# A change to a kernel

A Trainium2 kernel in Tile for eight cores. Each change is traced through the code before it is run; then its result is given, and at the end why.

## The inputs

From the reference program:

~~~python
D_MODEL = 1024
BATCH = 1
SEQ = 128
DEPTH = 1
DEC_BATCH = 1
DEC_SEQ = 1024
PAST_LEN = 128
GRID_W = 64
N_DIR = 2
N_DN_HEADS = 8
DN_HEAD_DIM = 128
D_DN = N_DN_HEADS * DN_HEAD_DIM
D_RG = 1024
N_RG_BLOCKS = 8
RG_BLOCK = D_RG // N_RG_BLOCKS
D_MIX = D_DN + D_RG
CONV_W = 4
CONV_PAD_L = 2
CONV_PAD_R = CONV_W - 1 - CONV_PAD_L
CHUNK = 64
RG_C = 8.0
EPS = 1e-6
OFF_Z = 3 * D_DN
OFF_B = 4 * D_DN
OFF_A = OFF_B + N_DIR * N_DN_HEADS
OFF_RX = OFF_A + N_DIR * N_DN_HEADS
OFF_RG = OFF_RX + D_RG
D_IN = OFF_RG + D_RG
kernel_name = 'hybrid_deltanet_rglru_diffusion_step'
_drawn_inputs = setup_float32
def setup_float32(seed: int = 0) -> dict:
    key = jax.random.key(0)
    ks = jax.random.split(key, 23)
    f32 = jnp.float32
    nrm = lambda k, shape, s: s * jax.random.normal(k, shape, f32)
    L = DEPTH
    dt = jnp.exp(jax.random.uniform(ks[14], (L, N_DIR, N_DN_HEADS), f32, math.log(1e-3), math.log(1e-1)))
    u = jax.random.uniform(ks[22], (L, N_DIR, D_RG), f32, 0.9, 0.999)
    log_sig = jnp.log(u) / RG_C
    return {
        'x_prompt': nrm(ks[0], (BATCH, SEQ, D_MODEL), 1.0),
        'x_sample': nrm(ks[1], (DEC_BATCH, DEC_SEQ, D_MODEL), 1.0),
        'state_delta': nrm(ks[2], (DEC_BATCH, L, N_DIR, N_DN_HEADS, DN_HEAD_DIM, DN_HEAD_DIM), 0.3),
        'state_rglru': nrm(ks[3], (DEC_BATCH, L, N_DIR, D_RG), 0.5),
        'c': nrm(ks[4], (DEC_BATCH, D_MODEL), 1.0),
        'c_ctx': nrm(ks[5], (D_MODEL,), 1.0),
        'ada_w': nrm(ks[6], (L, D_MODEL, 3 * D_MODEL), D_MODEL ** -0.5),
        'ada_b': nrm(ks[7], (L, 3 * D_MODEL), 0.02),
        'pre_norm_w': 1.0 + nrm(ks[8], (L, D_MODEL), 0.02),
        'post_norm_w': 1.0 + nrm(ks[9], (L, D_MODEL), 0.02),
        'w_in': nrm(ks[10], (L, D_MODEL, D_IN), D_MODEL ** -0.5),
        'w_out': nrm(ks[11], (L, D_MIX, D_MODEL), D_MIX ** -0.5),
        'dn_conv_w': nrm(ks[12], (L, CONV_W, 3 * D_DN), CONV_W ** -0.5),
        'dn_a_log': jnp.log(jax.random.uniform(ks[13], (L, N_DIR, N_DN_HEADS), f32, 1.0, 16.0)),
        'dn_dt_bias': dt + jnp.log(-jnp.expm1(-dt)),
        'dn_norm_w': 1.0 + nrm(ks[15], (L, DN_HEAD_DIM), 0.02),
        'rg_conv_w': nrm(ks[16], (L, CONV_W, D_RG), CONV_W ** -0.5),
        'rg_conv_b': nrm(ks[17], (L, D_RG), 0.01),
        'rg_w_r': nrm(ks[18], (L, N_DIR, N_RG_BLOCKS, RG_BLOCK, RG_BLOCK), RG_BLOCK ** -0.5),
        'rg_b_r': nrm(ks[19], (L, N_DIR, D_RG), 0.01),
        'rg_w_i': nrm(ks[20], (L, N_DIR, N_RG_BLOCKS, RG_BLOCK, RG_BLOCK), RG_BLOCK ** -0.5),
        'rg_b_i': nrm(ks[21], (L, N_DIR, D_RG), 0.01),
        'rg_lam': log_sig - jnp.log(-jnp.expm1(log_sig)),
    }
def setup_float32(seed=0):
    import zlib
    import numpy as np
    out = dict(_drawn_inputs(seed))
    spreads = {}
    factors = {'state_delta': 4.599,
     'state_rglru': 5.957,
     'post_norm_w': 15.892,
     'dn_norm_w': 27.297,
     'rg_conv_b': 3.656,
     'rg_b_r': 44.057,
     'rg_b_i': 8.0}
    for name, (base, spread) in spreads.items():
        noise = np.random.default_rng([zlib.crc32(name.encode()), seed]).standard_normal(out[name].shape)
        drawn = base * np.exp(spread * noise) if base else spread * noise
        out[name] = __import__('jax').numpy.asarray(drawn.astype(out[name].dtype))
    for name, factor in factors.items():
        out[name] = (out[name] * factor).astype(out[name].dtype)
    return out
def setup_inputs():
    return {k: jnp.asarray(v).astype(jnp.bfloat16) for k, v in setup_float32(0).items()}
~~~

## The kernel

This version passes the check below. Parts that the changes do not touch are left out, as marked.

~~~python
import math
import ml_dtypes
import numpy as np
import concourse.bass as bass
from concourse import mybir
BF = mybir.dt.bfloat16
F32 = mybir.dt.float32
AF = mybir.ActivationFunctionType
ALU = mybir.AluOpType
C8 = ("core_a", "core_b", "hbm")
GROUPS = [list(range(8))]
EPS = 1e-6
LEVELS = (2, 4, 8, 16, 32, 64)
def input_shard_spec():
    return {
        "x_sample": (None, C8, None),
        "x_prompt": (None, C8, None),
        "state_delta": (None, None, None, C8, None, None),
        "state_rglru": (None, None, None, C8),
        "ada_w": (None, None, C8),
        "ada_b": (None, C8),
        "dn_a_log": (None, None, C8),
# ... lines 23 to 30 left out
    }
def _consts():
    i = np.arange(128)
    p, f = i[:, None], i[None, :]
# ... lines 35 to 59 left out
    return np.concatenate(arrs, 1).astype(ml_dtypes.bfloat16), off
def _pos():
    quarter = 256
    freqs = np.exp(-math.log(10000.0) * np.arange(quarter, dtype=np.float32) / quarter)
    ar = np.arange(16, dtype=np.float32)[:, None] * freqs[None]
    ac = np.arange(64, dtype=np.float32)[:, None] * freqs[None]
    row = np.concatenate([np.sin(ar), np.cos(ar)], 1)
    col = np.concatenate([np.sin(ac), np.cos(ac)], 1)
    rows = np.repeat(row, 64, 0).reshape(8, 128, 512).transpose(1, 0, 2)
    cols = np.concatenate([col, col], 0)
    return (np.ascontiguousarray(rows).astype(ml_dtypes.bfloat16), cols.astype(ml_dtypes.bfloat16))
def kernel(tc, ins, outs):
    nc = tc.nc
    V, S, G, T = nc.vector, nc.scalar, nc.gpsimd, nc.tensor
# ... lines 74 to 79 left out
    NCC = cnp.shape[1]
    from contextlib import ExitStack
    st = ExitStack()
    sb = st.enter_context(tc.sbuf_pool(name="sb", bufs=1))
    pm = st.enter_context(tc.psum_pool(name="pm", bufs=4))
    po = st.enter_context(tc.psum_pool(name="po", bufs=4))
    pos = [0]
    def alloc(name, shape, dt, at=None):
        size = int(np.prod(shape[1:])) * mybir.dt.size(dt)
        size = (size + 31) // 32 * 32
        if at is None:
            at = pos[0]
            pos[0] += size
        return sb.tile(shape, dt, name=name, offset=at)
    def ps(dt=F32, n=512):
        return pm.tile([128, n], dt, name="m", tag="m")
    def ts(dt=F32, n=512):
        return po.tile([128, n], dt, name="o", tag="o")
    e1 = pos[0]
    XG = [alloc("xg%d" % h, [128, 8, 576], BF) for h in range(2)]
    ADA = alloc("ada", [128, 8, 384], BF)
    PER = alloc("per", [128, 512], BF)
    PEC = alloc("pec", [128, 512], BF)
    XS = [alloc("xs%d" % h, [128, 4, 144], BF) for h in range(2)]
    pos[0] = e1 + 32768
    WO = alloc("wo", [128, 16, 1024], BF, at=e1)
    e2 = pos[0]
    HT = alloc("ht", [128, 8, 1152], BF)
    W = alloc("w", [128, 6, 8, 128], BF)
    WBA = alloc("wba", [128, 8, 32], BF)
    UW = alloc("uw", [128, 9, 2, 2, 128], BF, at=e2)
    AQ = alloc("aq", [128, 8, 4, 128], BF, at=e2 + 9216)
    AA = [alloc("aa%d" % d, [128, 1152], F32, at=e2 + 18432 + 4608 * d) for d in (0, 1)]
    e3 = pos[0]
    RAW = alloc("raw", [128, 4, 1158], BF)
    SQ = alloc("sq", [128, 2, 1152], BF)
    TR = [alloc("tr%d" % d, [128, 1152], F32, at=e3 + 4640 * d) for d in (0, 1)]
    TI = [alloc("ti%d" % d, [128, 1152], BF, at=e3 + 9280 + 2304 * d) for d in (0, 1)]
    RECV1 = alloc("recv1", [128, 8, 160], BF, at=e3)
    RECV2 = alloc("recv2", [128, 8, 128], BF, at=e3 + 2560)
    ID = alloc("id", [128, 128], BF)
    CN = alloc("cn", [128, NCC], BF)
    C = {n: CN[:, o:o + w] for n, (o, w) in coff.items()}
    C["ident"] = ID[:]
    CF = alloc("cf", [128, 5, 128], F32)
    KQ = alloc("kq", [128, 2, 1152], BF)
    VT = alloc("vt", [128, 1152], BF)
    ZS = alloc("zs", [128, 1152], BF)
    GS = alloc("gs", [128, 1152], BF)
    XF = alloc("xf", [128, 1152], BF)
    PA = alloc("pa", [32, 128], BF)
    PB = alloc("pb", [32, 128], BF)
    PC = alloc("pc", [4, 3, 128], BF)
    AB = alloc("ab", [1, 4], BF)
    X = alloc("x", [128, 1024], BF)
    XP = alloc("xp", [16, 1024], BF)
    WRI = alloc("wri", [128, 2, 2, 128], BF)
    ST = alloc("st", [128, 2, 9, 128], BF)
    r8 = "(k p) -> k p"
    Y_ = nc.sync
    poolord = tc.manual_schedule(engines={mybir.EngineType.Pool, mybir.EngineType.Activation, mybir.EngineType.PE,
                                          mybir.EngineType.SP})
    poolord.__enter__()
    S.dma_start(out=PEC[:], in_=pc_dram[:, :])
    Y_.dma_start(out=X[:], in_=ins["x_sample"][0])
    S.dma_start(out=ID[:], in_=c_dram[:, 0:128])
    Y_.dma_start(out=PER[:], in_=pr_dram[:, bass.ds(pid, 1), :].rearrange("p o c -> p (o c)"))
    G.dma_start(out=PA[0:8, :], in_=ins["c_ctx"][:].rearrange(r8, p=128))
    S.dma_start(out=PA[8:16, :], in_=ins["c"][0].rearrange(r8, p=128))
    Y_.dma_start(out=XP[:], in_=ins["x_prompt"][0])
    G.dma_start(out=PA[16:19, :], in_=ins["ada_b"][0].rearrange(r8, p=128))
    G.dma_start(out=PA[19:27, :], in_=ins["pre_norm_w"][0].rearrange(r8, p=128))
    Y_.dma_start(out=ADA[:], in_=ins["ada_w"][0].rearrange("(k p) c -> p k c", p=128))
    win = ins["w_in"][0]
    def wload(g):
        base = (1024, 0, 2048, 4128, 3072, 5152)[g]
        Y_.dma_start(out=W[:, g, :, :],
                     in_=win[:, base:base + 1024][:, bass.ds(pid * 128, 128)].rearrange("(k p) c -> p k c", p=128))
    Y_.dma_start(out=CN[:], in_=c_dram[:, :])
    Y_.dma_start(out=WBA[:], in_=win[:, 4096:4128].rearrange("(k p) c -> p k c", p=128))
    def loads1():
        Y_.dma_start(out=PC[:], in_=ins["dn_conv_w"][0].rearrange("t (g c) -> t g c", g=3)[:, :, bass.ds(pid * 128, 128)])
        Y_.dma_start(out=AB[:, 0:2], in_=ins["dn_a_log"][0].rearrange("d o -> o d"))
        Y_.dma_start(out=AB[:, 2:4], in_=ins["dn_dt_bias"][0].rearrange("d o -> o d"))
        Y_.dma_start(out=PB[0:4, :], in_=ins["rg_conv_w"][0])
        Y_.dma_start(out=PB[4:5, :], in_=ins["rg_conv_b"][:, :])
        Y_.dma_start(out=PB[5:7, :], in_=ins["rg_b_r"][0])
        Y_.dma_start(out=PB[7:9, :], in_=ins["rg_b_i"][0])
        Y_.dma_start(out=PB[9:11, :], in_=ins["rg_lam"][0])
        Y_.dma_start(out=PB[11:13, :], in_=ins["state_rglru"][0, 0])
        Y_.dma_start(out=PB[13:14, :], in_=ins["dn_norm_w"][:, :])
        Y_.dma_start(out=PB[14:22, :], in_=ins["post_norm_w"][0].rearrange(r8, p=128))
    def loads2():
        for g in (0, 1, 3, 2, 4, 5):
            wload(g)
        Y_.dma_start(out=WRI[:, 0], in_=ins["rg_w_r"][0, :, 0].rearrange("d k j -> k d j"))
        Y_.dma_start(out=WRI[:, 1], in_=ins["rg_w_i"][0, :, 0].rearrange("d k j -> k d j"))
        Y_.dma_start(out=ST[:, 0, 0, :], in_=ins["state_delta"][0, 0, 0, 0])
        Y_.dma_start(out=ST[:, 1, 7, :], in_=ins["state_delta"][0, 0, 1, 0])
        for q in range(4):
            kk = (8, 12, 0, 4)[q]
            Y_.dma_start(out=WO[:, kk:kk + 4, :],
                         in_=ins["w_out"][0, kk * 128:(kk + 4) * 128, :].rearrange("(k p) c -> p k c", p=128))
    NH = alloc("nh", [128, 12], F32)
    PH = alloc("ph", [128, 12], F32)
    V.memset(NH[:], -0.5)
    V.memset(PH[:], 0.5)
    BCON = alloc("bcon", [128, 2], F32)
    V.memset(BCON[:], 128.0 * EPS * EPS)
    PAc = alloc("pac", [128, 32], F32)
    SC = alloc("sc", [128, 2, 8], BF)
    MY = alloc("my", [128, 6], F32)
    MOD = alloc("mod", [128, 8, 6], F32)
    SS = alloc("ss", [128, 2], F32)
    RSTD = alloc("rstd", [128, 2], F32)
    JUNK = alloc("junk", [128, 1024], BF)
    DG = alloc("dg", [128, 144], BF)
    GRP = ((0, 4), (4, 8), (8, 9))
    e4 = pos[0]
    PBUF = {}
    for g, (a, b_) in enumerate(GRP):
        for b in LEVELS:
            PBUF[g, b] = alloc("pl%d_%d" % (g, b), [128, 2, b_ - a, 128], BF)
    V.memset(SS[:], 1.0)
    S.activation(RSTD[:, 0:1], SS[:, 0:1], AF.Silu)
    for lo, hi in ((0, 2), (1026, 1029), (1157, 1158)):
        G.memset(RAW[:, :, lo:hi], 0.0)
    V.tensor_tensor(X[:, 0:512], X[:, 0:512], PER[:], ALU.add)
    V.tensor_tensor(X[:, 512:1024], X[:, 512:1024], PEC[:], ALU.add)
    S.activation(JUNK[:], X[:], AF.Square, accum_out=SS[:, 0:1])
    S.activation(JUNK[0:16, :], XP[:], AF.Square, accum_out=SS[0:16, 1:2])
    for c, m in ((0, 128), (1, 16)):
        G.tensor_scalar(RSTD[0:m, c:c + 1], SS[0:m, c:c + 1], 1.0 / 1024, EPS, ALU.mult, ALU.add)
        G.tensor_tensor(RSTD[0:m, c:c + 1], RSTD[0:m, c:c + 1], NH[0:m, 0:1], ALU.pow)
    tpa = ps(BF, 1024)
    T.transpose(tpa[:, 0:27], PA[0:27, :], C["ident"][0:27, 0:27])
    S.activation(SC[:].rearrange("p a b -> p (a b)"), tpa[:, 0:16], AF.Silu)
    V.tensor_scalar(DG[:, 0:128], C["ident"], RSTD[:, 0:1], None, ALU.mult)
    V.tensor_scalar(DG[0:16, 128:144], C["ident"][0:16, 0:16], RSTD[0:16, 1:2], None, ALU.mult)
    ccx = tc.collective(replica_groups=GROUPS, shared_outs=[XG[0][:], XG[1][:], MOD[:]], sems=3)
    cc = ccx.__enter__()
    xincs = []
    def xsend(h):
        for kk in (0, 2):
            p = ps()
# ... lines 225 to 261 left out
    MODv = MOD[:].rearrange("p s (j a) -> p (s j) a", a=2)
    SCL = alloc("scl", [128, 8, 2], F32)
# ... lines 264 to 278 left out
    CW = alloc("cw", [128, 16], F32)
# ... lines 280 to 282 left out
    ABC = alloc("abc", [128, 4], F32)
# ... lines 284 to 286 left out
    PBc = alloc("pbc", [128, 24], F32)
    V.tensor_copy(PBc[:, 0:22], tpb[:, 0:22])
    V.tensor_copy(CW[:, 12:16], PBc[:, 0:4])
    CWG = (1, 0, 2, 3)
    CD = alloc("cd", [128, 4, 4, 128], BF)
    for r in range(4):
        for t in range(4):
            (V if r < 2 else G).tensor_scalar(CD[:, r, t, :], C["ident"], CW[:, CWG[r] * 4 + t:CWG[r] * 4 + t + 1],
                                              None, ALU.mult)
    for b in LEVELS:
        for g in range(3):
            if g or b > 4:
                G.memset(PBUF[g, b][:], 0.0)
    CH = ((0, 512), (512, 512), (1024, 128))
    def roff(t0):
        return t0 + 2 if t0 < 1024 else t0 + 5
    def proj(g, evac):
        for t0, n in CH:
            p = ps()
            for k in range(8):
                T.matmul(p[:, 0:n], W[:, g, k, :], HT[:, k, t0:t0 + n], start=(k == 0), stop=(k == 7))
            evac(p, t0, n)
    def raw_evac(r):
        def f(p, t0, n):
            o = RAW[:, r, roff(t0):roff(t0) + n]
            if r < 2 and (t0 // 512) % 2 == 0:
                V.tensor_copy(o, p[:, 0:n])
            else:
                S.copy(o, p[:, 0:n])
        return f
    def conv(r, evac, later=None):
        for t0, n in CH:
            p = ps()
            for t in range(4):
                o = roff(t0) - 2 + t
                T.matmul(p[:, 0:n], CD[:, r, t, :], RAW[:, r, o:o + n], start=(t == 0), stop=(t == 3))
            if later is None:
                evac(p, t0, n)
            else:
                later.append((p, t0, n))
    def ba():
        p = ps()
        T.matmul(p[:, 0:288], C["zeros"], CN[:, 0:288], start=True, stop=False, skip_group_check=True)
        for i in range(9):
            for k in range(8):
                T.matmul(p[:, i * 32:(i + 1) * 32], HT[:, k, i * 128:(i + 1) * 128], WBA[:, k, :],
                         start=False, stop=(k == 7), skip_group_check=True)
        return p
    pba = ba()
    BA = alloc("ba", [128, 9, 4], F32)
    V.tensor_copy(BA[:], pba[:, 0:288].rearrange("p (i g h) -> p i g h", g=4, h=8)[:, :, :, bass.ds(pid, 1)]
                  .rearrange("p i g o -> p i (g o)"))
    BE = alloc("be", [128, 9, 2], F32)
    GG = alloc("gg", [128, 9, 2], F32)
    t1 = alloc("t1", [128, 9, 2], F32)
    t2 = alloc("t2", [128, 9, 2], F32)
    NEA = alloc("nea", [128, 2], F32)
# ... lines 344 to 347 left out
    V.scalar_tensor_tensor(t2[:], t1[:], -1.0, t1[:], ALU.mult, ALU.min)
    S.activation(t2[:], t2[:], AF.Exp)
    S.activation(NEA[:], ABC[:, 0:2], AF.Exp)
    SPL = alloc("spl", [128, 4], F32)
    V.scalar_tensor_tensor(SPL[:, 0:2], PBc[:, 9:11], -1.0, PBc[:, 9:11], ALU.mult, ALU.min)
    S.activation(SPL[:, 0:2], SPL[:, 0:2], AF.Exp)
    S.activation(t2[:], t2[:], AF.Ln, bias=1.0)
    S.activation(SPL[:, 0:2], SPL[:, 0:2], AF.Ln, bias=1.0)
    V.scalar_tensor_tensor(t1[:], t1[:], 0.0, t2[:], ALU.max, ALU.add)
    V.scalar_tensor_tensor(GG[:], t1[:], -1.0, NEA[:].unsqueeze(1).broadcast_to([128, 9, 2]), ALU.mult, ALU.mult)
    HC = alloc("hc", [128, 4], F32)
    V.tensor_scalar(SPL[:, 2:4], PBc[:, 9:11], -1.0, 0.0, ALU.mult, ALU.max)
    V.tensor_tensor(SPL[:, 0:2], SPL[:, 0:2], SPL[:, 2:4], ALU.add)
    V.tensor_scalar(HC[:, 0:2], SPL[:, 0:2], -4.0, None, ALU.mult)
    V.tensor_scalar(HC[:, 2:4], SPL[:, 0:2], 2.0, None, ALU.mult)
    proj(0, raw_evac(0))
    kconv = []
    conv(0, None, kconv)
    pg = ts()
    for j, (m, d) in enumerate(((0, 0), (1, 0), (4, 0), (2, 1), (3, 1), (4, 1))):
        T.matmul(pg[:, j * 9:(j + 1) * 9], CF[:, m, :], GG[:, :, d], start=True, stop=True)
    EX = alloc("ex", [128, 6, 9], F32)
    S.activation(EX[:].rearrange("p a b -> p (a b)"), pg[:, 0:54], AF.Exp)
    e5 = pos[0]
    RG_ = alloc("rmat", [128, 2, 9, 128], BF)
    for d, m in ((0, "LE"), (1, "GE")):
        V.tensor_tensor(RG_[:, d], C[m].unsqueeze(1).broadcast_to([128, 9, 128]),
                        GG[:, :, d].unsqueeze(2).broadcast_to([128, 9, 128]), ALU.mult)
    D = alloc("d", [128, 9, 4, 128], BF)
    NA = alloc("na", [128, 2, 2, 9, 128], BF)
    def decay(i):
        p = ts()
        for d, (m, ng) in enumerate((("GT", "NEGF"), ("LT", "NEGB"))):
            o = d * 256
            T.matmul(p[:, o:o + 128], C["ident"], C[ng], start=True, stop=False)
            T.matmul(p[:, o:o + 128], C[m], RG_[:, d, i, :], start=False, stop=True)
            T.matmul(p[:, o + 128:o + 256], C["ones"], RG_[:, d, i, :], start=True, stop=True)
        S.activation(D[:, i].rearrange("p a c -> p (a c)"), p[:], AF.Exp)
    for i in range(9):
        decay(i)
    def silu_sq(p, t0, n):
        S.activation(KQ[:, 0, t0:t0 + n], p[:, 0:n], AF.Silu)
        S.activation(SQ[:, 0, t0:t0 + n], KQ[:, 0, t0:t0 + n], AF.Square)
    for a in kconv:
        silu_sq(*a)
    pss = ps()
    for i in range(9):
        T.matmul(pss[:, i:i + 1], SQ[:, 0, i * 128:(i + 1) * 128], C["ones"][:, 0:1], start=True, stop=True)
    SK = alloc("sk", [128, 9], F32)
    RK2 = alloc("rk2", [128, 9], F32)
    IK = alloc("ik", [128, 9], F32)
    GAM = alloc("gam", [128, 2, 9], F32)
    KDS = alloc("kds", [128, 2, 9], F32)
    NEG = alloc("neg", [128, 2, 9], F32)
    V.tensor_scalar(SK[:], pss[:, 0:9], EPS, None, ALU.add)
    V.reciprocal(RK2[:], SK[:])
    V.tensor_tensor(GAM[:], BE[:].rearrange("p i d -> p d i"), RK2[:].unsqueeze(1).broadcast_to([128, 2, 9]), ALU.mult)
    G.tensor_tensor(IK[:], SK[:], PH[:, 0:9], ALU.pow)
    poolord.__exit__(None, None, None)
    def gram_k(i):
        pk = ts()
        sl = slice(i * 128, (i + 1) * 128)
        T.matmul(pk[:, 0:128], KQ[:, 0, sl], KQ[:, 0, sl], start=True, stop=True)
        for d in (0, 1):
            V.scalar_tensor_tensor(NA[:, d, 0, i, :], pk[:, 0:128], GAM[:, d, i:i + 1], D[:, i, 2 * d, :],
                                   ALU.mult, ALU.mult)
    def gram_q(a, b_):
        n = b_ - a
        for d in (0, 1):
            G.tensor_tensor(D[:, a:b_, 2 * d, :], D[:, a:b_, 2 * d, :],
                            GAM[:, d, a:b_].unsqueeze(2).broadcast_to([128, n, 128]), ALU.mult)
        pk = ps()
        for i in range(a, b_):
            sl = slice(i * 128, (i + 1) * 128)
            T.matmul(pk[:, (i - a) * 128:(i - a + 1) * 128], KQ[:, 0, sl], KQ[:, 1, sl], start=True, stop=True)
        for d in (0, 1):
            V.tensor_tensor(NA[:, d, 1, a:b_, :], pk[:, 0:n * 128].rearrange("p (i c) -> p i c", c=128),
                            D[:, a:b_, 2 * d, :], ALU.mult)
    e6 = pos[0]
    XX = alloc("xx", [128, 2, 9, 128], BF)
    YY = alloc("yy", [128, 2, 9, 128], BF)
    def half(tile, a, n, b, own, w=9):
        ap = tile[:]
        off = a * 128 + (0 if own else b)
        ds_ = w * 128 + (b if own else -b)
        return bass.AP(ap.tensor, ap.offset + off, [ap.ap[0], [ds_, 2], [2 * b, n * 64 // b], [1, b]])
    def half1(tile, d, i, b, own):
        e = d if own else 1 - d
        return tile[:, d, i, :].rearrange("p (q two b) -> p q two b", two=2, b=b)[:, :, e, :]
    def tri_init(g):
        a, b_ = GRP[g]
        n = b_ - a
        V.tensor_tensor(YY[:, :, a:b_], NA[:, :, 0, a:b_, :],
                        C["M1"].rearrange("p (d c) -> p d c", d=2).unsqueeze(2).broadcast_to([128, 2, n, 128]), ALU.mult)
        V.tensor_tensor(YY[:, :, a:b_], YY[:, :, a:b_],
                        C["ident"].unsqueeze(1).unsqueeze(1).broadcast_to([128, 2, n, 128]), ALU.add)
        p = ts(BF, 1024)
        for d in (0, 1):
            for i in range(n):
                u = d * n + i
                T.transpose(p[:, u * 128:(u + 1) * 128], YY[:, d, a + i, :], C["ident"])
        S.copy(XX[:, :, a:b_], p[:, 0:2 * n * 128].rearrange("p (d i c) -> p d i c", d=2, c=128))
    def tri_p(g, b):
        a, b_ = GRP[g]
        n = b_ - a
        PL = PBUF[g, b]
        pp = ts()
        for d in (0, 1):
            for i in range(n):
                o = (d * n + i) * 64
                T.matmul(pp[:, o:o + 64].rearrange("p (q b) -> p q b", b=b), NA[:, d, 0, a + i, :],
                         half1(XX, d, a + i, b, True), start=True, stop=True)
        m = C["ML%d" % b].rearrange("p (d c) -> p d c", d=2).unsqueeze(2).broadcast_to([128, 2, n, 64])
        for d in (0, 1):
            V.tensor_tensor(PL[:, d, :, :].rearrange("p n (q two b) -> p n q two b", two=2, b=b)[:, :, :, d, :],
                            pp[:, d * n * 64:(d + 1) * n * 64].rearrange("p (n q b) -> p n q b", n=n, b=b),
                            C["ML%d" % b][:, d * 64:(d + 1) * 64].rearrange("p (q b) -> p q b", b=b)
                            .unsqueeze(1).broadcast_to([128, n, 64 // b, b]), ALU.mult)
    def tri_u(g, b):
        a, b_ = GRP[g]
        n = b_ - a
        PL = PBUF[g, b]
        flat = lambda t: t[:, 0:2 * n * 64].rearrange("p (d q b) -> p d q b", d=2, b=b)
        py = ts()
        T.matmul(flat(py), C["ident"], half(YY, a, n, b, False), start=True, stop=False, skip_group_check=True)
        for d in (0, 1):
            for i in range(n):
                o = (d * n + i) * 64
                T.matmul(py[:, o:o + 64].rearrange("p (q b) -> p q b", b=b), PL[:, d, i, :],
                         half1(YY, d, a + i, b, False), start=False, stop=True, skip_group_check=True)
        if b < 64:
            px = ts()
            for d in (0, 1):
                for i in range(n):
                    o = (d * n + i) * 64
                    T.matmul(px[:, o:o + 64].rearrange("p (q b) -> p q b", b=b), YY[:, d, a + i, :],
                             half1(PL, d, i, b, True), start=True, stop=True)
            xo = half(XX, a, n, b, True)
            V.tensor_tensor(xo, flat(px), xo, ALU.add)
        S.copy(half(YY, a, n, b, False), flat(py))
    for i in range(8):
        gram_k(i)
        if i % 4 == 3:
            tri_init(i // 4)
    gram_k(8)
    tri_init(2)
    for b in LEVELS:
        for g in range(3):
            tri_p(g, b)
        for g in range(3):
            tri_u(g, b)
    G.tensor_tensor(KDS[:], GAM[:], EX[:, 1::3, :], ALU.mult)
    V.tensor_scalar(NEG[:], EX[:, 0::3, :], -1.0, None, ALU.mult)
    GP = alloc("gp", [128, 8, 2], F32)
    V.tensor_tensor(GP[:], MODv[:, 16:24, :], PBc[:, 14:22].unsqueeze(2).broadcast_to([128, 8, 2]), ALU.mult)
    GR = alloc("gr", [128, 2, 1024], BF)
    GDT = alloc("gdt", [128, 4, 128], BF)
    for w in (1, 0):
        for h in (0, 1):
            p = ps()
            for k in range(4):
                G.tensor_scalar(GDT[:, k, :], C["ident"], GP[:, h * 4 + k, w:w + 1], None, ALU.mult)
                T.matmul(p[:, k * 128:(k + 1) * 128], C["ones"], GDT[:, k, :], start=True, stop=True)
            S.copy(GR[:, w, h * 512:(h + 1) * 512], p[:])
    proj(1, raw_evac(1))
    conv(1, lambda p, t0, n: S.activation(KQ[:, 1, t0:t0 + n], p[:, 0:n], AF.Silu))
    for a, b_ in GRP:
        gram_q(a, b_)
    proj(3, raw_evac(3))
    conv(3, lambda p, t0, n: S.activation(XF[:, t0:t0 + n], p[:, 0:n], AF.Identity, bias=PBc[:, 4:5]))
    S.activation(SQ[:, 1, :], KQ[:, 1, :], AF.Square, scale=math.sqrt(128.0 * 128.0 * EPS))
    pqs = ps()
    for i in range(9):
        T.matmul(pqs[:, i:i + 1], SQ[:, 1, i * 128:(i + 1) * 128], C["ones"][:, 0:1], start=True, stop=True)
    QS = alloc("qs", [128, 9], F32)
    V.tensor_scalar(QS[:], pqs[:, 0:9], 1.0 / 128, 128.0 * EPS * EPS, ALU.mult, ALU.add)
    proj(2, raw_evac(2))
    conv(2, lambda p, t0, n: S.activation(VT[:, t0:t0 + n], p[:, 0:n], AF.Silu))
    KT = alloc("kt", [128, 9, 128], BF)
    TOK = alloc("tok", [128, 9, 3, 128], BF)
    KD = alloc("kd", [128, 9, 2, 128], BF)
    for a, b in ((0, 4), (4, 8), (8, 9)):
        n = b - a
        p = ps(BF, 1024)
        for i in range(a, b):
            T.transpose(p[:, (i - a) * 128:(i - a + 1) * 128], KQ[:, 0, i * 128:(i + 1) * 128], C["ident"])
        S.copy(KT[:, a:b, :].rearrange("p i c -> p (i c)"), p[:, 0:n * 128])
        pv = ps(BF, 1024)
        for i in range(a, b):
            T.transpose(pv[:, (i - a) * 128:(i - a + 1) * 128], VT[:, i * 128:(i + 1) * 128], C["ident"])
        V.tensor_tensor(TOK[:, a:b, 1, :], pv[:, 0:n * 128].rearrange("p (i c) -> p i c", c=128),
                        IK[:, a:b].unsqueeze(2).broadcast_to([128, n, 128]), ALU.mult)
    for d in (0, 1):
        G.tensor_tensor(TOK[:, 0:8, 2 * d, :], KT[:, 0:8, :], NEG[:, d, 0:8].unsqueeze(2).broadcast_to([128, 8, 128]), ALU.mult)
        G.tensor_tensor(KD[:, :, d, :], KT[:], KDS[:, d, :].unsqueeze(2).broadcast_to([128, 9, 128]), ALU.mult)
    HB = alloc("hb", [128, 4], F32)
    V.tensor_scalar(HB[:], PBc[:, 5:9], 0.5, None, ALU.mult)
    for d in (0, 1):
        for t0, n in CH:
            for w, dst in ((0, TR), (1, TI)):
                p = ps()
                T.matmul(p[:, 0:n], WRI[:, w, d, :], XF[:, t0:t0 + n], start=True, stop=True)
                S.activation(dst[d][:, t0:t0 + n], p[:, 0:n], AF.Tanh, scale=0.5, bias=HB[:, 2 * w + d:2 * w + d + 1])
    proj(4, lambda p, t0, n: S.activation(ZS[:, t0:t0 + n], p[:, 0:n], AF.Silu))
    proj(5, lambda p, t0, n: S.activation(GS[:, t0:t0 + n], p[:, 0:n], AF.Silu))
    for d in (0, 1):
        S.activation(AA[d][:], TR[d][:], AF.Exp, scale=HC[:, d:d + 1], bias=HC[:, d:d + 1])
        S.activation(TR[d][:], TR[d][:], AF.Tanh, scale=HC[:, 2 + d:3 + d], bias=HC[:, 2 + d:3 + d])
    RGS = alloc("rgs", [128, 2], BF)
    BX = [alloc("bx%d" % d, [128, 1152], BF, at=e5 + 2304 * d) for d in (0, 1)]
    HH = BX
    for d in (0, 1):
        G.tensor_scalar(TI[d][:], TI[d][:], 1.0, None, ALU.add)
        G.tensor_tensor(TI[d][:], TI[d][:], XF[:], ALU.mult)
        S.activation(BX[d][:], TR[d][:], AF.Sqrt, scale=0.25)
        V.tensor_tensor(TI[d][:], BX[d][:], TI[d][:], ALU.mult)
        V.scalar_tensor_tensor(BX[d][:], AA[d][:], 1.0, TI[d][:], ALU.add, ALU.mult)
        h0 = PBc[:, 11 + d:12 + d]
        if d == 0:
            V.tensor_tensor_scan(HH[d][:, 0:1024], AA[d][:, 0:1024], BX[d][:, 0:1024], h0, ALU.mult, ALU.add)
            V.tensor_tensor_scan(HH[d][:, 1024:1152], AA[d][:, 1024:1152], BX[d][:, 1024:1152], 0.0, ALU.mult, ALU.add)
            V.tensor_copy(RGS[:, 0:1], HH[0][:, 1151:1152])
        else:
            V.tensor_tensor_scan(HH[d][:, 1023::-1], AA[d][:, 1023::-1], BX[d][:, 1023::-1], h0, ALU.mult, ALU.add)
            V.tensor_tensor_scan(HH[d][:, 1151:1023:-1], AA[d][:, 1151:1023:-1], BX[d][:, 1151:1023:-1], 0.0, ALU.mult, ALU.add)
            V.tensor_copy(RGS[:, 1:2], HH[1][:, 1024:1025])
    SEND1 = alloc("send1", [128, 8, 160], BF)
    SEND2 = alloc("send2", [128, 8, 128], BF)
    V.tensor_tensor(HH[0][:], HH[0][:], HH[1][:], ALU.add)
    V.tensor_tensor(SEND1[:, :, 0:128], HH[0][:, 0:1024].rearrange("p (r c) -> p r c", c=128),
                    GS[:, 0:1024].rearrange("p (r c) -> p r c", c=128), ALU.mult)
    V.tensor_tensor(SEND1[:, :, 128:144], HH[0][:, 1024:1152].rearrange("p (r c) -> p r c", c=16),
                    GS[:, 1024:1152].rearrange("p (r c) -> p r c", c=16), ALU.mult)
    prg = ps(BF, 1024)
    T.transpose(prg[0:2, 0:128], RGS[:], C["ident"])
    RGT = alloc("rgt", [2, 128], BF)
    V.tensor_copy(RGT[:], prg[0:2, 0:128])
    QD = alloc("qd", [128, 4, 2, 128], BF)
    def post(i):
        p = ts()
        for d in (0, 1):
            if i < 8:
                T.matmul(p[:, d * 256:(d + 1) * 256], YY[:, d, i, :],
                         TOK[:, i, d:d + 2, :].rearrange("p a c -> p (a c)"), start=True, stop=True)
            else:
                o = d * 256 + (128 if d == 0 else 0)
                T.matmul(p[:, o:o + 128], YY[:, d, i, :], TOK[:, i, 1, :], start=True, stop=True)
        if i < 8:
            S.copy(UW[:, i].rearrange("p d a c -> p (d a c)"), p[:])
        else:
            for d in (0, 1):
                o = d * 256 + (128 if d == 0 else 0)
                S.copy(UW[:, i, d, 1 - d, :], p[:, o:o + 128])
            return
        pa = ts()
        qd = QD[:, i % 4]
        G.tensor_tensor(qd, KQ[:, 1, i * 128:(i + 1) * 128].unsqueeze(1).broadcast_to([128, 2, 128]),
                        D[:, i, 1::2, :], ALU.mult)
        T.matmul(pa[:], C["zeros"], CN[:, 0:512], start=True, stop=False, skip_group_check=True)
        T.matmul(pa[:, 256:512], C["ident"], qd.rearrange("p d c -> p (d c)"), start=False, stop=False, skip_group_check=True)
        for d in (0, 1):
            w = UW[:, i, d, d, :]
            T.matmul(pa[:, d * 128:(d + 1) * 128], w, KD[:, i, d, :], start=False, stop=True, skip_group_check=True)
            T.matmul(pa[:, 256 + d * 128:384 + d * 128], w, NA[:, d, 1, i, :], start=False, stop=True, skip_group_check=True)
        if i % 2:
            V.tensor_copy(AQ[:, i].rearrange("p a c -> p (a c)"), pa[:])
        else:
            S.copy(AQ[:, i].rearrange("p a c -> p (a c)"), pa[:])
    post(8)
    SDO = alloc("sdo", [128, 2, 128], BF)
    psd = ps()
    for d in (0, 1):
        T.matmul(psd[:, d * 128:(d + 1) * 128], KD[:, 8, d, :], UW[:, 8, d, 1 - d, :], start=True, stop=True)
    S.copy(SDO[:].rearrange("p d c -> p (d c)"), psd[:, 0:256])
    for i in (0, 7, 1, 6, 2, 5, 3, 4):
        post(i)
    for j in range(7):
        for d in (0, 1):
            i = j if d == 0 else 7 - j
            nx = i + 1 if d == 0 else i - 1
            p = ts()
            T.matmul(p[:, 0:128], KD[:, i, d, :], UW[:, i, d, 1 - d, :], start=True, stop=False)
            T.matmul(p[:, 0:128], AQ[:, i, d, :], ST[:, d, i, :], start=False, stop=True)
            V.scalar_tensor_tensor(ST[:, d, nx, :], ST[:, d, i, :], EX[:, 3 * d + 2, i:i + 1], p[:, 0:128],
                                   ALU.mult, ALU.add)
    def dn_out(a, b_):
        n = (b_ - a) * 128
        SO = alloc("so%d" % a, [128, n], BF, at=e6 + 256 * a)
        OT = alloc("ot%d" % a, [128, n], BF, at=e6 + 2304 + 256 * a)
        p = ts()
        T.matmul(p[:, 0:n], C["zeros"], CN[:, 0:n], start=True, stop=False, skip_group_check=True)
        for i in range(a, b_):
            o = p[:, (i - a) * 128:(i - a + 1) * 128]
            for d in (0, 1):
                T.matmul(o, UW[:, i, d, 1 - d, :], NA[:, d, 1, i, :], start=False, stop=False, skip_group_check=True)
        if a < 8:
            for i in range(a, b_):
                o = p[:, (i - a) * 128:(i - a + 1) * 128]
                for d in (0, 1):
                    T.matmul(o, ST[:, d, i, :], AQ[:, i, 2 + d, :], start=False, stop=False, skip_group_check=True)
        tok = slice(a * 128, b_ * 128)
        S.activation(SO[:, 0:n], p[:, 0:n], AF.Square)
        m = b_ - a
        p2 = ps()
        for i in range(m):
            T.matmul(p2[:, i:i + 1], SO[:, i * 128:(i + 1) * 128], C["ones"][:, 0:1], start=True, stop=True)
        F = alloc("f%d" % a, [128, 4], F32)
        V.scalar_tensor_tensor(F[:, 0:m], p2[:, 0:m], 1.0 / 128, QS[:, a:b_], ALU.mult, ALU.add)
        S.activation(F[:, 0:m], F[:, 0:m], AF.Sqrt)
        V.reciprocal(F[:, 0:m], F[:, 0:m])
        DF = alloc("df%d" % a, [128, n], BF, at=e6 + 4608 + 256 * a)
        for i in range(m):
            V.tensor_scalar(DF[:, i * 128:(i + 1) * 128], C["ident"], F[:, i:i + 1], None, ALU.mult)
        FA = ps()
        T.matmul(FA[:, 0:n], C["ones"], DF[:], start=True, stop=True)
        V.scalar_tensor_tensor(OT[:, 0:n], p[:, 0:n], PBc[:, 13:14], ZS[:, tok], ALU.mult, ALU.mult)
        c = 128 if a < 8 else 16
        dst = SEND2[:, a:b_, :] if a < 8 else SEND1[:, :, 144:160]
        V.tensor_tensor(dst, OT[:, 0:n].rearrange("p (r c) -> p r c", c=c),
                        FA[:, 0:n].rearrange("p (r c) -> p r c", c=c), ALU.mult)
    dn_out(8, 9)
    dn_out(0, 4)
    dn_out(4, 8)
    a2a = "R p S f -> S p R f"
    def exchange(recv, send):
        with tc.collective(replica_groups=GROUPS, shared_outs=[recv[:]], sems=1) as cc:
            (rs,) = cc.sems
            inc = cc.remote_dma_broadcast_einops(recv[:], send[:], remote_sem=rs, rearrange=a2a)
            cc.wait_inc(rs, inc, acquire=[recv[:]])
    FIN = alloc("fin", [128, 1024], BF)
    FP = alloc("fp", [16, 1024], BF)
    def out_norm(ys, m, gr, xres, dst):
        sx = alloc("sx%d" % m, [128, 4], F32)
        for h in range(2):
            S.activation(JUNK[0:m, h * 512:(h + 1) * 512], ys[h][0:m, :], AF.Square, accum_out=sx[0:m, h:h + 1])
        G.tensor_tensor(sx[0:m, 2:3], sx[0:m, 0:1], sx[0:m, 1:2], ALU.add)
        G.tensor_scalar(sx[0:m, 2:3], sx[0:m, 2:3], 1.0 / 1024, EPS, ALU.mult, ALU.add)
        G.tensor_tensor(sx[0:m, 2:3], sx[0:m, 2:3], NH[0:m, 0:1], ALU.pow)
        for h in range(2):
            hs = slice(h * 512, (h + 1) * 512)
            yb = alloc("yb%d%d" % (m, h), [128, 512], BF, at=e3 + 4608 + 1024 * (h + (2 if m == 128 else 0)))
            V.scalar_tensor_tensor(yb[0:m, :], ys[h][0:m, :], sx[0:m, 2:3], gr[0:m, hs], ALU.mult, ALU.mult)
            V.tensor_tensor(dst[0:m, hs], yb[0:m, :], xres[0:m, hs], ALU.add)
    exchange(RECV1, SEND1)
    exchange(RECV2, SEND2)
    ys = [ps() for _ in range(2)]
    for src in range(8):
        for h in range(2):
            T.matmul(ys[h][:], RECV1[:, src, 0:128], WO[:, 8 + src, h * 512:(h + 1) * 512],
                     start=(src == 0), stop=False)
    GFIN = alloc("gfin", [128, 8, 1024], BF, at=e2)
    GFP = alloc("gfp", [16, 8, 1024], BF, at=e4)
    GSD = alloc("gsd", [128, 8, 256], BF, at=e4 + 16384)
    GRG = alloc("grg", [2, 8, 128], BF)
    for src in range(8):
        for h in range(2):
            T.matmul(ys[h][:], RECV2[:, src, :], WO[:, src, h * 512:(h + 1) * 512], start=False, stop=(src == 7))
    out_norm(ys, 128, GR[:, 1, :], X, FIN)
    yp = [ps() for _ in range(2)]
    for src in range(8):
        for t in (1, 0):
# ... lines 709 to 717 left out
    S.dma_start(out=outs[1][0].rearrange("(r p) c -> p r c", r=8), in_=GFIN[:])
    with tc.collective(replica_groups=GROUPS, shared_outs=[GSD[:], GFP[:], GRG[:]], sems=3) as cc:
        s0, s1, s2 = cc.sems
        i2 = cc.remote_dma_broadcast_einops(GRG[:], RGT[:], remote_sem=s2, repeat="R p f -> S p R f")
        i0 = cc.remote_dma_broadcast_einops(GSD[:], SDO[:].rearrange("p d c -> p (d c)"), remote_sem=s0, repeat="R p f -> S p R f")
        i1 = cc.remote_dma_broadcast_einops(GFP[:], FP[:], remote_sem=s1, repeat="R p f -> S p R f")
        cc.wait_inc(s2, i2, acquire=[GRG[:]])
        cc.wait_inc(s0, i0, acquire=[GSD[:]])
        cc.wait_inc(s1, i1, acquire=[GFP[:]])
    nc.sync.dma_start(out=outs[3][0, 0].rearrange("d (r p) -> d r p", r=8), in_=GRG[:])
    nc.sync.dma_start(out=outs[0][0].rearrange("(r p) c -> p r c", r=8), in_=GFP[:])
    for d in (0, 1):
        nc.sync.dma_start(out=outs[2][0, 0, d].rearrange("h k v -> k h v"), in_=GSD[:, :, d * 128:(d + 1) * 128])
    print("SBUF per partition", pos[0])
    st.close()
~~~

## The check

Each version is built for the chip and then run in the instruction-level simulator with its race detector on. The run must end, and the outputs must be finite and agree with the reference within bounds. A version can fail by a data race, a semaphore race, a deadlock, NaN or inf, wrong values, a read of memory that it has not written, or a refusal by the build. The simulator fills memory that was never written with NaN and refuses most reads of bytes that still belong to an earlier tile. Tile gives a tile its slot at its first write; tiles of one tag take their slots in the order in which the code first writes them, while other ready work may be reordered; a deadlock over slots is found when the kernel is built.

## Change 1, to the kernel above

~~~diff
--- before.py
+++ after.py
@@ -107,8 +107,6 @@
     HT = alloc("ht", [128, 8, 1152], BF)
     W = alloc("w", [128, 6, 8, 128], BF)
     WBA = alloc("wba", [128, 8, 32], BF)
-    UW = alloc("uw", [128, 9, 2, 2, 128], BF, at=e2)
-    AQ = alloc("aq", [128, 8, 4, 128], BF, at=e2 + 9216)
     AA = [alloc("aa%d" % d, [128, 1152], F32, at=e2 + 18432 + 4608 * d) for d in (0, 1)]
     e3 = pos[0]
     RAW = alloc("raw", [128, 4, 1158], BF)
@@ -200,6 +198,8 @@
     for g, (a, b_) in enumerate(GRP):
         for b in LEVELS:
             PBUF[g, b] = alloc("pl%d_%d" % (g, b), [128, 2, b_ - a, 128], BF)
+    UW = alloc("uw", [128, 9, 2, 2, 128], BF, at=e4)
+    AQ = alloc("aq", [128, 8, 4, 128], BF, at=e4 + 9216)
     V.memset(SS[:], 1.0)
     S.activation(RSTD[:, 0:1], SS[:, 0:1], AF.Silu)
     for lo, hi in ((0, 2), (1026, 1029), (1157, 1158)):
@@ -300,8 +300,8 @@
     CH = ((0, 512), (512, 512), (1024, 128))
     def roff(t0):
         return t0 + 2 if t0 < 1024 else t0 + 5
-    def proj(g, evac):
-        for t0, n in CH:
+    def proj(g, evac, ch=CH):
+        for t0, n in ch:
             p = ps()
             for k in range(8):
                 T.matmul(p[:, 0:n], W[:, g, k, :], HT[:, k, t0:t0 + n], start=(k == 0), stop=(k == 7))
@@ -309,7 +309,7 @@
     def raw_evac(r):
         def f(p, t0, n):
             o = RAW[:, r, roff(t0):roff(t0) + n]
-            if r < 2 and (t0 // 512) % 2 == 0:
+            if r < 2 or (t0 // 512) % 2 == 0:
                 V.tensor_copy(o, p[:, 0:n])
             else:
                 S.copy(o, p[:, 0:n])
@@ -361,8 +361,11 @@
     V.tensor_scalar(HC[:, 0:2], SPL[:, 0:2], -4.0, None, ALU.mult)
     V.tensor_scalar(HC[:, 2:4], SPL[:, 0:2], 2.0, None, ALU.mult)
     proj(0, raw_evac(0))
-    kconv = []
-    conv(0, None, kconv)
+    proj(1, raw_evac(1), CH[0:1])
+    def silu_sq(p, t0, n):
+        S.activation(KQ[:, 0, t0:t0 + n], p[:, 0:n], AF.Silu)
+        S.activation(SQ[:, 0, t0:t0 + n], KQ[:, 0, t0:t0 + n], AF.Square)
+    conv(0, silu_sq)
     pg = ts()
     for j, (m, d) in enumerate(((0, 0), (1, 0), (4, 0), (2, 1), (3, 1), (4, 1))):
         T.matmul(pg[:, j * 9:(j + 1) * 9], CF[:, m, :], GG[:, :, d], start=True, stop=True)
@@ -383,34 +386,21 @@
             T.matmul(p[:, o:o + 128], C[m], RG_[:, d, i, :], start=False, stop=True)
             T.matmul(p[:, o + 128:o + 256], C["ones"], RG_[:, d, i, :], start=True, stop=True)
         S.activation(D[:, i].rearrange("p a c -> p (a c)"), p[:], AF.Exp)
-    for i in range(9):
-        decay(i)
-    def silu_sq(p, t0, n):
-        S.activation(KQ[:, 0, t0:t0 + n], p[:, 0:n], AF.Silu)
-        S.activation(SQ[:, 0, t0:t0 + n], KQ[:, 0, t0:t0 + n], AF.Square)
-    for a in kconv:
-        silu_sq(*a)
-    pss = ps()
-    for i in range(9):
-        T.matmul(pss[:, i:i + 1], SQ[:, 0, i * 128:(i + 1) * 128], C["ones"][:, 0:1], start=True, stop=True)
     SK = alloc("sk", [128, 9], F32)
     RK2 = alloc("rk2", [128, 9], F32)
     IK = alloc("ik", [128, 9], F32)
     GAM = alloc("gam", [128, 2, 9], F32)
     KDS = alloc("kds", [128, 2, 9], F32)
     NEG = alloc("neg", [128, 2, 9], F32)
-    V.tensor_scalar(SK[:], pss[:, 0:9], EPS, None, ALU.add)
-    V.reciprocal(RK2[:], SK[:])
-    V.tensor_tensor(GAM[:], BE[:].rearrange("p i d -> p d i"), RK2[:].unsqueeze(1).broadcast_to([128, 2, 9]), ALU.mult)
-    G.tensor_tensor(IK[:], SK[:], PH[:, 0:9], ALU.pow)
-    poolord.__exit__(None, None, None)
-    def gram_k(i):
-        pk = ts()
-        sl = slice(i * 128, (i + 1) * 128)
-        T.matmul(pk[:, 0:128], KQ[:, 0, sl], KQ[:, 0, sl], start=True, stop=True)
-        for d in (0, 1):
-            V.scalar_tensor_tensor(NA[:, d, 0, i, :], pk[:, 0:128], GAM[:, d, i:i + 1], D[:, i, 2 * d, :],
-                                   ALU.mult, ALU.mult)
+    def gram_k(a, b_):
+        pk = ps()
+        for i in range(a, b_):
+            sl = slice(i * 128, (i + 1) * 128)
+            T.matmul(pk[:, (i - a) * 128:(i - a + 1) * 128], KQ[:, 0, sl], KQ[:, 0, sl], start=True, stop=True)
+        for i in range(a, b_):
+            for d in (0, 1):
+                V.scalar_tensor_tensor(NA[:, d, 0, i, :], pk[:, (i - a) * 128:(i - a + 1) * 128], GAM[:, d, i:i + 1],
+                                       D[:, i, 2 * d, :], ALU.mult, ALU.mult)
     def gram_q(a, b_):
         n = b_ - a
         for d in (0, 1):
@@ -485,12 +475,25 @@
             xo = half(XX, a, n, b, True)
             V.tensor_tensor(xo, flat(px), xo, ALU.add)
         S.copy(half(YY, a, n, b, False), flat(py))
-    for i in range(8):
-        gram_k(i)
-        if i % 4 == 3:
-            tri_init(i // 4)
-    gram_k(8)
+    for i in range(4):
+        decay(i)
+    pss = ps()
+    for i in range(9):
+        T.matmul(pss[:, i:i + 1], SQ[:, 0, i * 128:(i + 1) * 128], C["ones"][:, 0:1], start=True, stop=True)
+    V.tensor_scalar(SK[:], pss[:, 0:9], EPS, None, ALU.add)
+    V.reciprocal(RK2[:], SK[:])
+    V.tensor_tensor(GAM[:], BE[:].rearrange("p i d -> p d i"), RK2[:].unsqueeze(1).broadcast_to([128, 2, 9]), ALU.mult)
+    G.tensor_tensor(IK[:], SK[:], PH[:, 0:9], ALU.pow)
+    gram_k(0, 4)
+    for i in range(4, 8):
+        decay(i)
+    tri_init(0)
+    gram_k(4, 8)
+    decay(8)
+    tri_init(1)
+    gram_k(8, 9)
     tri_init(2)
+    poolord.__exit__(None, None, None)
     for b in LEVELS:
         for g in range(3):
             tri_p(g, b)
@@ -498,23 +501,10 @@
             tri_u(g, b)
     G.tensor_tensor(KDS[:], GAM[:], EX[:, 1::3, :], ALU.mult)
     V.tensor_scalar(NEG[:], EX[:, 0::3, :], -1.0, None, ALU.mult)
-    GP = alloc("gp", [128, 8, 2], F32)
-    V.tensor_tensor(GP[:], MODv[:, 16:24, :], PBc[:, 14:22].unsqueeze(2).broadcast_to([128, 8, 2]), ALU.mult)
-    GR = alloc("gr", [128, 2, 1024], BF)
-    GDT = alloc("gdt", [128, 4, 128], BF)
-    for w in (1, 0):
-        for h in (0, 1):
-            p = ps()
-            for k in range(4):
-                G.tensor_scalar(GDT[:, k, :], C["ident"], GP[:, h * 4 + k, w:w + 1], None, ALU.mult)
-                T.matmul(p[:, k * 128:(k + 1) * 128], C["ones"], GDT[:, k, :], start=True, stop=True)
-            S.copy(GR[:, w, h * 512:(h + 1) * 512], p[:])
-    proj(1, raw_evac(1))
+    proj(1, raw_evac(1), CH[1:])
     conv(1, lambda p, t0, n: S.activation(KQ[:, 1, t0:t0 + n], p[:, 0:n], AF.Silu))
     for a, b_ in GRP:
         gram_q(a, b_)
-    proj(3, raw_evac(3))
-    conv(3, lambda p, t0, n: S.activation(XF[:, t0:t0 + n], p[:, 0:n], AF.Identity, bias=PBc[:, 4:5]))
     S.activation(SQ[:, 1, :], KQ[:, 1, :], AF.Square, scale=math.sqrt(128.0 * 128.0 * EPS))
     pqs = ps()
     for i in range(9):
@@ -540,6 +530,56 @@
     for d in (0, 1):
         G.tensor_tensor(TOK[:, 0:8, 2 * d, :], KT[:, 0:8, :], NEG[:, d, 0:8].unsqueeze(2).broadcast_to([128, 8, 128]), ALU.mult)
         G.tensor_tensor(KD[:, :, d, :], KT[:], KDS[:, d, :].unsqueeze(2).broadcast_to([128, 9, 128]), ALU.mult)
+    QD = alloc("qd", [128, 4, 2, 128], BF)
+    def post(i):
+        p = ts()
+        for d in (0, 1):
+            if i < 8:
+                T.matmul(p[:, d * 256:(d + 1) * 256], YY[:, d, i, :],
+                         TOK[:, i, d:d + 2, :].rearrange("p a c -> p (a c)"), start=True, stop=True)
+            else:
+                o = d * 256 + (128 if d == 0 else 0)
+                T.matmul(p[:, o:o + 128], YY[:, d, i, :], TOK[:, i, 1, :], start=True, stop=True)
+        if i < 8:
+            S.copy(UW[:, i].rearrange("p d a c -> p (d a c)"), p[:])
+        else:
+            for d in (0, 1):
+                o = d * 256 + (128 if d == 0 else 0)
+                S.copy(UW[:, i, d, 1 - d, :], p[:, o:o + 128])
+            return
+        pa = ts()
+        qd = QD[:, i % 4]
+        G.tensor_tensor(qd, KQ[:, 1, i * 128:(i + 1) * 128].unsqueeze(1).broadcast_to([128, 2, 128]),
+                        D[:, i, 1::2, :], ALU.mult)
+        T.matmul(pa[:], C["zeros"], CN[:, 0:512], start=True, stop=False, skip_group_check=True)
+        T.matmul(pa[:, 256:512], C["ident"], qd.rearrange("p d c -> p (d c)"), start=False, stop=False, skip_group_check=True)
+        for d in (0, 1):
+            w = UW[:, i, d, d, :]
+            T.matmul(pa[:, d * 128:(d + 1) * 128], w, KD[:, i, d, :], start=False, stop=True, skip_group_check=True)
+            T.matmul(pa[:, 256 + d * 128:384 + d * 128], w, NA[:, d, 1, i, :], start=False, stop=True, skip_group_check=True)
+        if i % 2:
+            V.tensor_copy(AQ[:, i].rearrange("p a c -> p (a c)"), pa[:])
+        else:
+            S.copy(AQ[:, i].rearrange("p a c -> p (a c)"), pa[:])
+    post(8)
+    SDO = alloc("sdo", [128, 2, 128], BF)
+    psd = ps()
+    for d in (0, 1):
+        T.matmul(psd[:, d * 128:(d + 1) * 128], KD[:, 8, d, :], UW[:, 8, d, 1 - d, :], start=True, stop=True)
+    S.copy(SDO[:].rearrange("p d c -> p (d c)"), psd[:, 0:256])
+    for i in (0, 7, 1, 6, 2, 5, 3, 4):
+        post(i)
+    for j in range(7):
+        for d in (0, 1):
+            i = j if d == 0 else 7 - j
+            nx = i + 1 if d == 0 else i - 1
+            p = ts()
+            T.matmul(p[:, 0:128], KD[:, i, d, :], UW[:, i, d, 1 - d, :], start=True, stop=False)
+            T.matmul(p[:, 0:128], AQ[:, i, d, :], ST[:, d, i, :], start=False, stop=True)
+            V.scalar_tensor_tensor(ST[:, d, nx, :], ST[:, d, i, :], EX[:, 3 * d + 2, i:i + 1], p[:, 0:128],
+                                   ALU.mult, ALU.add)
+    proj(3, raw_evac(3))
+    conv(3, lambda p, t0, n: S.activation(XF[:, t0:t0 + n], p[:, 0:n], AF.Identity, bias=PBc[:, 4:5]))
     HB = alloc("hb", [128, 4], F32)
     V.tensor_scalar(HB[:], PBc[:, 5:9], 0.5, None, ALU.mult)
     for d in (0, 1):
@@ -557,8 +597,7 @@
     BX = [alloc("bx%d" % d, [128, 1152], BF, at=e5 + 2304 * d) for d in (0, 1)]
     HH = BX
     for d in (0, 1):
-        G.tensor_scalar(TI[d][:], TI[d][:], 1.0, None, ALU.add)
-        G.tensor_tensor(TI[d][:], TI[d][:], XF[:], ALU.mult)
+        V.scalar_tensor_tensor(TI[d][:], TI[d][:], 1.0, XF[:], ALU.add, ALU.mult)
         S.activation(BX[d][:], TR[d][:], AF.Sqrt, scale=0.25)
         V.tensor_tensor(TI[d][:], BX[d][:], TI[d][:], ALU.mult)
         V.scalar_tensor_tensor(BX[d][:], AA[d][:], 1.0, TI[d][:], ALU.add, ALU.mult)
@@ -582,54 +621,6 @@
     T.transpose(prg[0:2, 0:128], RGS[:], C["ident"])
     RGT = alloc("rgt", [2, 128], BF)
     V.tensor_copy(RGT[:], prg[0:2, 0:128])
-    QD = alloc("qd", [128, 4, 2, 128], BF)
-    def post(i):
-        p = ts()
-        for d in (0, 1):
-            if i < 8:
-                T.matmul(p[:, d * 256:(d + 1) * 256], YY[:, d, i, :],
-                         TOK[:, i, d:d + 2, :].rearrange("p a c -> p (a c)"), start=True, stop=True)
-            else:
-                o = d * 256 + (128 if d == 0 else 0)
-                T.matmul(p[:, o:o + 128], YY[:, d, i, :], TOK[:, i, 1, :], start=True, stop=True)
-        if i < 8:
-            S.copy(UW[:, i].rearrange("p d a c -> p (d a c)"), p[:])
-        else:
-            for d in (0, 1):
-                o = d * 256 + (128 if d == 0 else 0)
-                S.copy(UW[:, i, d, 1 - d, :], p[:, o:o + 128])
-            return
-        pa = ts()
-        qd = QD[:, i % 4]
-        G.tensor_tensor(qd, KQ[:, 1, i * 128:(i + 1) * 128].unsqueeze(1).broadcast_to([128, 2, 128]),
-                        D[:, i, 1::2, :], ALU.mult)
-        T.matmul(pa[:], C["zeros"], CN[:, 0:512], start=True, stop=False, skip_group_check=True)
-        T.matmul(pa[:, 256:512], C["ident"], qd.rearrange("p d c -> p (d c)"), start=False, stop=False, skip_group_check=True)
-        for d in (0, 1):
-            w = UW[:, i, d, d, :]
-            T.matmul(pa[:, d * 128:(d + 1) * 128], w, KD[:, i, d, :], start=False, stop=True, skip_group_check=True)
-            T.matmul(pa[:, 256 + d * 128:384 + d * 128], w, NA[:, d, 1, i, :], start=False, stop=True, skip_group_check=True)
-        if i % 2:
-            V.tensor_copy(AQ[:, i].rearrange("p a c -> p (a c)"), pa[:])
-        else:
-            S.copy(AQ[:, i].rearrange("p a c -> p (a c)"), pa[:])
-    post(8)
-    SDO = alloc("sdo", [128, 2, 128], BF)
-    psd = ps()
-    for d in (0, 1):
-        T.matmul(psd[:, d * 128:(d + 1) * 128], KD[:, 8, d, :], UW[:, 8, d, 1 - d, :], start=True, stop=True)
-    S.copy(SDO[:].rearrange("p d c -> p (d c)"), psd[:, 0:256])
-    for i in (0, 7, 1, 6, 2, 5, 3, 4):
-        post(i)
-    for j in range(7):
-        for d in (0, 1):
-            i = j if d == 0 else 7 - j
-            nx = i + 1 if d == 0 else i - 1
-            p = ts()
-            T.matmul(p[:, 0:128], KD[:, i, d, :], UW[:, i, d, 1 - d, :], start=True, stop=False)
-            T.matmul(p[:, 0:128], AQ[:, i, d, :], ST[:, d, i, :], start=False, stop=True)
-            V.scalar_tensor_tensor(ST[:, d, nx, :], ST[:, d, i, :], EX[:, 3 * d + 2, i:i + 1], p[:, 0:128],
-                                   ALU.mult, ALU.add)
     def dn_out(a, b_):
         n = (b_ - a) * 128
         SO = alloc("so%d" % a, [128, n], BF, at=e6 + 256 * a)
@@ -668,6 +659,17 @@
     dn_out(8, 9)
     dn_out(0, 4)
     dn_out(4, 8)
+    GP = alloc("gp", [128, 8, 2], F32)
+    V.tensor_tensor(GP[:], MODv[:, 16:24, :], PBc[:, 14:22].unsqueeze(2).broadcast_to([128, 8, 2]), ALU.mult)
+    GR = alloc("gr", [128, 2, 1024], BF)
+    GDT = alloc("gdt", [128, 8, 128], BF)
+    for w in (1, 0):
+        for h in (0, 1):
+            p = ps()
+            for k in range(4):
+                G.tensor_scalar(GDT[:, h * 4 + k, :], C["ident"], GP[:, h * 4 + k, w:w + 1], None, ALU.mult)
+                T.matmul(p[:, k * 128:(k + 1) * 128], C["ones"], GDT[:, h * 4 + k, :], start=True, stop=True)
+            S.copy(GR[:, w, h * 512:(h + 1) * 512], p[:])
     a2a = "R p S f -> S p R f"
     def exchange(recv, send):
         with tc.collective(replica_groups=GROUPS, shared_outs=[recv[:]], sems=1) as cc:
@@ -690,6 +692,8 @@
             V.tensor_tensor(dst[0:m, hs], yb[0:m, :], xres[0:m, hs], ALU.add)
     exchange(RECV1, SEND1)
     exchange(RECV2, SEND2)
+    tailord = tc.manual_schedule(engines={mybir.EngineType.PE})
+    tailord.__enter__()
     ys = [ps() for _ in range(2)]
     for src in range(8):
         for h in range(2):
@@ -728,5 +732,6 @@
     nc.sync.dma_start(out=outs[0][0].rearrange("(r p) c -> p r c", r=8), in_=GFP[:])
     for d in (0, 1):
         nc.sync.dma_start(out=outs[2][0, 0, d].rearrange("h k v -> k h v"), in_=GSD[:, :, d * 128:(d + 1) * 128])
+    tailord.__exit__(None, None, None)
     print("SBUF per partition", pos[0])
     st.close()
~~~

### Trace

1. The hunks in order.
 - `UW` and `AQ` move from `e2` (over `HT`, `W`) to `e4` (over `PBUF`).
 - `proj` gains a chunk list.
 - `raw_evac` sends more copies to Vector.
 - `proj(1)` is split: chunk 0 early, the rest late. `conv(0)` evacuates directly with `silu_sq`.
 - `gram_k` becomes grouped, with one tag "m" bank per group. `decay`, `pss`, `gram_k` and `tri_init` are interleaved, and `poolord` closes after `tri_init(2)`.
 - The `GP`/`GR`/`GDT` block moves behind `dn_out`, and `GDT` grows from 4 to 8 blocks.
 - `post`, `SDO` and the state loop move ahead of `proj(3)`/`conv(3)`.
 - Two Pool ops on `TI` become one Vector op.
 - `tailord` puts PE under a manual schedule in the tail.

2. Bytes of the moved tiles. `UW` is 9·2·2·128·2 = 9216 and `AQ` is 8·4·128·2 = 8192, so they cover e4 to e4+17408. `PBUF` is 6·2048 + 6·2048 + 6·512 = 27648, so nothing behind `PBUF` is touched. The move is also needed: `proj(3)`, `proj(4)` and `proj(5)` now read `HT` and `W` after `post`, and the old place would have overwritten `HT`.

3. Can `UW` be written while a `PBUF` level is live? `post(8)` reads only `YY[:, d, 8, :]`, group 2, while group 0 of level 64 might still be in `tri_u`. `UW` starts on `PBUF[0,2]`, and `UW` and `AQ` together cover all of group 0 and part of group 1. Its first write, `S.copy(UW[:, i, d, 1 - d, :], ...)`, stands after every `tri_u` in the code. The releases of those tiles depend on earlier instructions only, so the write waits for them and no later instruction is needed to free the bytes.

4. Later users of e4. `GFP` covers e4 to e4+16384, and `GSD` e4+16384 to e4+20480. Both now lie over `UW`/`AQ` as well. The last reads are in `dn_out(4, 8)`: `UW[:, i, d, 1 - d, :]` and `AQ[:, i, 2 + d, :]`. The remote writes come in the last collective, whose `shared_outs=[GSD[:], GFP[:], GRG[:]]` names both tiles. Each peer also sends `FP` only after both exchanges, and these need every core's `SEND2`, made at the end of `dn_out`. That closes the remote overwrite.

5. `RAW` overlays. `TR` covers e3 to e3+9248 and `TI` covers e3+9280 to e3+13888, over `RAW` (9264 bytes, padded to 9280) and `SQ`. The last reader of `RAW` is now `conv(3)` instead of `conv(2)`; both precede the first Tanh into `TR`. The `pqs` matmuls, the last readers of `SQ[:, 1]`, precede `TI`. `AA` at e2+18432 lies over `W` and is written after `proj(5)`, as the code order states.

6. The split `proj(1)`. Chunk 0 fills `RAW[:, 1, 2:514]`. `CH[1:]` fills 514:1026 and 1029:1157. The columns 0:2, 1026:1029 and 1157:1158 come from the Pool memsets. `conv(1)` follows both parts, so all 1158 columns are written. `W[:, 1]` is the second load in `loads2`, ahead of `WO` on SP. The call to `loads2` is in left-out lines.

7. `gram_k(0, 4)`: four 128-column fp32 products fill 512 columns, one bank; each is `start=True, stop=True`. A later start clears has_written bits of the whole bank but not data, as the Trainium skill's PSUM page says, and none of these accumulates. `GAM` is written by Vector above it. `D` for 0..3 comes from the first four `decay` calls, 4..7 from the next four, 8 from `decay(8)`; each set is coded before its reader. `gram_q`, which scales `D` in place, still follows all `gram_k` calls.

8. Could PE in program order deadlock on slots? In this span, `proj` and `conv` each hold a tag "m" bank until its evacuation, and `pss` holds one until `SK`. `decay` and `tri_init` hold one tag "o" bank each until an Activation instruction. Every release follows from an instruction earlier in the code than the next claim beyond four. Activation order has D exps for 4..7 before the `XX` copy of `tri_init(0)`, and none of those exps needs `XX`. No cycle appears.

9. `post` in its earlier place. `TOK`, `KD`, `NEG`, `KDS`, `NA[:, d, 1]`, `KQ[:, 1]` and `EX` are all produced above it. `UW[:, 8, d, d]` is never written, and also never read: `SDO` and `dn_out` use index `1 - d`. `QD` slot i % 4 is reused under tracked reads. `p` and `pa` use two of four "o" banks. `dn_out` still overwrites `XX`/`YY` bytes only after all `post` calls.

10. The Vector fusion. `V.scalar_tensor_tensor(TI[d][:], TI[d][:], 1.0, XF[:], ALU.add, ALU.mult)` has two SBUF inputs starting at partition 0, equal widths and an exact in-place output. It drops one bf16 rounding, which does not worsen the values. `raw_evac` reads PSUM from Vector, which is legal.

11. `GR` and `GDT`. `MOD`, read through `MODv`, and `PBc` have no later overlay, so the late `GP` reads good bytes. `w` = 1 fills `GDT` 0..7 and `w` = 0 rewrites them after the matmuls that read them. `GR` is complete in code before `out_norm`.

12. Space. `GDT` adds 1024 bytes. Up to `WBA` is 64000; through `ST`, without `CN`, 105568; through `PBUF` 136160; through `NA` 164416; through `YY` 174112. `KD` with `QS` brings 188000; `SDO` 190560; `SEND2` 195232; `GP`, `GR` and `GDT` 201792; `FP` 205888; `GRG` with the `sx` tiles 208000. `CN` is partly left out: the names used (`ident`, `zeros`, `ones`, six masks, `M1`, six `ML`) suggest 2176 columns, 4352 bytes, giving 212352. About 208 KiB is 212992 by the Trainium skill's SBUF page. It fits by about 500 bytes on the printed names, though unseen constants or allocations would narrow that.

13. `tailord`. PE takes `RECV1` products, then `RECV2`, then the `yp` work, all in code order. Two `ys` and two `yp` banks make four of tag "m"; the `GR` banks are freed by `S.copy` earlier. Lines 709 to 717 are left out, but order alone adds no backward dependence.

14. Weighing: no race, unwritten read or cycle was found. The riskiest access is `UW` over live `PBUF`, closed by its first write standing behind all `tri_u` readers. The thin space margin is the remaining doubt, since the total rests partly on left-out lines. The forecast is a pass.

Verdict before the run: it passes the check (chance of passing: 77 in 100).

### Result

The version passed the check.

## Why change 1 passed

A near version deadlocked:

~~~text
concourse.bass_interp.DeadlockException: Deadlock detected!
Tile uw_121 (needed by I-1312, InstTensorCopy from kernel.py::548) is waiting for a slot of tag 'offset=32768 bytes=9216 bufs=1 align_bytes=32' of pool 'sb' (bufs=1); live tiles on the bytes of that tag's free slots: ht_118.
Tile o_1336 (needed by I-1338, InstMatmult from kernel.py::554) is waiting for a slot of tag 'o' (without tag= or offset=, a tile's tag is its name) of pool 'po' (bufs=4); all of that tag's slots are held by o_1309, o_1319, o_1323, o_1332.
If the tiles on a line above must be live at the same time, raise bufs= for their tag or give some of them another tag.
[cut]
~~~

From that version to this one:

~~~diff
--- before.py
+++ after.py
@@ -108,6 +108,4 @@
     W = alloc("w", [128, 6, 8, 128], BF)
     WBA = alloc("wba", [128, 8, 32], BF)
-    UW = alloc("uw", [128, 9, 2, 2, 128], BF, at=e2)
-    AQ = alloc("aq", [128, 8, 4, 128], BF, at=e2 + 9216)
     AA = [alloc("aa%d" % d, [128, 1152], F32, at=e2 + 18432 + 4608 * d) for d in (0, 1)]
     e3 = pos[0]
@@ -201,4 +199,6 @@
         for b in LEVELS:
             PBUF[g, b] = alloc("pl%d_%d" % (g, b), [128, 2, b_ - a, 128], BF)
+    UW = alloc("uw", [128, 9, 2, 2, 128], BF, at=e4)
+    AQ = alloc("aq", [128, 8, 4, 128], BF, at=e4 + 9216)
     V.memset(SS[:], 1.0)
     S.activation(RSTD[:, 0:1], SS[:, 0:1], AF.Silu)
~~~

The most fragile place is where `UW` lies once `post` runs ahead of `proj(3)`. At `at=e2` its 9216 bytes fall inside `HT`, which `proj(3)`, `proj(4)` and `proj(5)` still read after `post`. The near version kept that address. Its message says `uw_121`, at offset 32768 with 9216 bytes, waits while `ht_118` is live on those bytes.

The message also shows a matmul waiting for a tag "o" slot with all four held. The first copy into `UW` could not run, so the "o" banks of `post` were not evacuated. PE is no longer in program order there, since `poolord` has closed, so that stall alone need not hold the projections that would have released `HT`. Likely `psd` closes the cycle: its matmuls read `UW[:, 8]`, and the tag "m" banks of `proj(3)` are first written after `psd`. The cut message does not name the rest of the cycle.

The two moved lines, `at=e4` and `at=e4 + 9216`, put `UW` and `AQ` on 17408 of the 27648 `PBUF` bytes. The last readers of those tiles are the `tri_u` matmuls. They stand before `post(8)` in the code, and nothing after `post` is needed to finish them, so the slot comes free. The rule is from the message: a tile gets its bytes only when the tiles living there are released. The code shows that the last readers of `HT` come after `UW`'s first write, and those of `PBUF` before it.

On a chip. No chip run of this version is shown, and a pass in the simulator leaves that open.

The trace in hindsight. Steps 2 and 3 decided it: step 2 saw that `HT` and `W` are read after `post`, and step 3 that `PBUF` is finished before `UW` is written. Step 2 is false in "the old place would have overwritten `HT`": Tile holds the write back until `HT` is released, and the near version ended in a deadlock. Step 1 is false in "over `HT`, `W`": the 17408 bytes of `UW` and `AQ` end inside the 18432 of `HT` and do not reach `W`. Step 3 is false in that `post(8)` reads only `YY`: it also reads `TOK[:, 8, 1, :]`. In step 4 the argument from the exchanges covers `FP`; the data of `SDO`, sent to `GSD` over the last 1024 bytes of `AQ`, need no exchange, and for them the step rests on `shared_outs`, which names both tiles. Steps 6, 12 and 13 leaned on left-out lines; step 12's 4352 bytes for `CN` is a guess from names. The result settles the doubts about space and about slots under the PE order.

To carry over. When work that writes an overlaid tile is moved earlier, check that every reader of the tile already on those bytes still comes before its first write; otherwise Tile waits for a release that the waiting work may itself block.
